# Tree attention: V staged and spread eight heads at a time, K and Q transposes merged into one PSUM tile with one evacuation, normalisation moved one trip earlier and stores moved up to match

A Trainium2 kernel in Tile, reviewed for correctness before it was run.

## The reference

~~~python
import numpy as np
def setup_inputs():
    batch, heads, seq, dim = 8, 12, 512, 64
    depth = int(np.log2(seq))
    return {
        "Q": np.random.randn(batch, heads, seq, dim).astype(np.float32),
        "K": np.random.randn(batch, heads, seq, dim).astype(np.float32),
        "V": np.random.randn(batch, heads, seq, dim).astype(np.float32),
    }
def reference(Q: np.ndarray, K: np.ndarray, V: np.ndarray) -> np.ndarray:
    batch, heads, seq, dim = Q.shape
    scale = 1.0 / np.sqrt(dim)
    mask = np.zeros((seq, seq))
    for i in range(seq):
        mask[i, i] = 1
        parent = i
        while parent > 0:
            parent = (parent - 1) // 2
            mask[i, parent] = 1
    scores = np.einsum('bhqd,bhkd->bhqk', Q, K) * scale
    scores = scores + (1 - mask) * (-1e9)
    weights = np.exp(scores - np.max(scores, axis=-1, keepdims=True))
    weights = weights / (np.sum(weights, axis=-1, keepdims=True) + 1e-10)
    return np.einsum('bhqk,bhkd->bhqd', weights, V).astype(np.float32)
import numpy as _np_drawn
_drawn = setup_inputs
def setup_inputs():
    _np_drawn.random.seed(105976188)
    return _drawn()
~~~

## The kernel before

This version passed the check below.

~~~python
from contextlib import ExitStack
import numpy as np
import ml_dtypes
import concourse.bass as bass
import concourse.tile as tile
from concourse import bass_utils, mybir
from concourse._compat import with_exitstack
CODE = 2048.0
UNITS = (
    ("A", 0), ("B", 0), ("L", 3), ("L", 1), ("A", 3), ("B", 3),
    ("T", 0), ("T", 3), ("T", 2), ("T", 1),
    ("A", 2), ("B", 2), ("L", 0), ("L", 2), ("A", 1), ("B", 1),
)
ROWS = {"T": 0, "L": 32, "A": 64, "B": 96}
TOP = 6
TILE2 = (0, 12, 10, 2)
SELF = (2, 3, 2, 3)
def _psum_unit(u):
    return 9 * (u % 2) + u // 2
def _slot_layout(t):
    found = sorted((_psum_unit(u), ROWS[kind]) for u, (kind, s) in enumerate(UNITS) if s == t)
    return [r for _, r in found], [u for u, _ in found]
def _nodes(u0):
    return np.concatenate(
        [4 * (ROWS[kind] + np.arange(32)) + t for kind, t in UNITS[u0:u0 + 4]]
    )
def _path(n):
    return [1.0 if c == "1" else -1.0 for c in bin(n + 1)[3:]]
def _mask_codes():
    k1 = np.zeros((64, 128), np.float32)
    q1 = np.zeros((64, 4, 128), np.float32)
    k2 = np.zeros((64, 128), np.float32)
    q2 = np.zeros((64, 4, 96), np.float32)
    def key(codes, row, bits, col, node):
        path = _path(node)
        assert len(path) <= bits
        codes[row:row + len(path), col] = np.array(path) * CODE
        codes[row + bits, col] = -len(path) * CODE
    def query(codes, row, bits, col, node):
        path = _path(node)[:bits]
        codes[(slice(row, row + len(path)),) + col] = path
        codes[(row + bits,) + col] = 1.0
    for c, node in enumerate(_nodes(TOP)):
        key(k1, 0, 7, c, node)
    for t in range(4):
        for c, node in enumerate(_nodes(TILE2[t])):
            key(k2, 10 * t, 9, c, node)
        for p in range(128):
            node = 4 * p + t
            query(q1, 0, 7, (t, p), node)
            if p >= 32:
                query(q2, 10 * (SELF[t] if p < 64 else t), 9, (t, p - 32), node)
    both = np.concatenate([k1, q1.reshape(64, -1), k2, q2.reshape(64, -1)], axis=1)
    return np.concatenate([both, both], axis=0)
def _permutations():
    eye = np.eye(128, dtype=np.float32)
    out = [eye]
    for t in range(4):
        out += [eye[:, r:r + 32] for r in _slot_layout(t)[0]]
    return np.concatenate(out, axis=1)
@with_exitstack
def kernel_body(
    ctx: ExitStack,
    tc: tile.TileContext,
    Q: bass.AP,
    K: bass.AP,
    V: bass.AP,
    out: bass.AP,
):
    nc = tc.nc
    B, H, S, D = Q.shape
    P = nc.NUM_PARTITIONS
    assert S == 512 and D == 64 and P == 128 and (B * H) % 4 == 0
    scale = float(1.0 / np.sqrt(D))
    NQ = B * H // 4
    NP = 2 * NQ
    fp32 = mybir.dt.float32
    bf16 = mybir.dt.bfloat16
    AF = mybir.ActivationFunctionType
    ALU = mybir.AluOpType
    Qr = Q.rearrange("b h (p t) d -> p (b h) (t d)", t=4)
    Kr = K.rearrange("b h (p t) d -> p (b h) (t d)", t=4)
    Vr = V.rearrange("b h (p t) d -> p (b h) (t d)", t=4)
    Or = out.rearrange("b h (p t) d -> p (b h) (t d)", t=4)
    const_np = np.concatenate([_permutations(), _mask_codes()], axis=1)
    const_dram = nc.inline_tensor(const_np.astype(ml_dtypes.bfloat16), name="tree_consts")
    ctx.enter_context(tc.manual_schedule())
    consts = ctx.enter_context(tc.tile_pool(name="consts", bufs=1))
    loads = ctx.enter_context(tc.tile_pool(name="loads", bufs=8))
    work = ctx.enter_context(tc.tile_pool(name="work", bufs=4))
    etpool = ctx.enter_context(tc.tile_pool(name="etpool", bufs=3))
    small = ctx.enter_context(tc.tile_pool(name="small", bufs=4))
    opool = ctx.enter_context(tc.tile_pool(name="opool", bufs=9))
    psS = ctx.enter_context(tc.tile_pool(name="psS", bufs=1, space=bass.MemoryType.PSUM))
    psT = ctx.enter_context(tc.tile_pool(name="psT", bufs=1, space=bass.MemoryType.PSUM))
    psO = ctx.enter_context(tc.tile_pool(name="psO", bufs=1, space=bass.MemoryType.PSUM))
    ctile = consts.tile([P, const_np.shape[1]], bf16)
    nc.sync.dma_start(out=ctile[:, :], in_=const_dram.ap())
    ident = ctile[:, 0:128]
    perms = [ctile[:, 128 + 128 * t:256 + 128 * t] for t in range(4)]
    k1code = ctile[:, 640:768]
    q1code = ctile[:, 768:1280]
    k2code = ctile[:, 1280:1408]
    q2code = ctile[:, 1408:1792]
    warm = small.tile([P, 1], fp32, name="warm")
    nc.vector.memset(warm[:, :], 0.0)
    nc.scalar.activation(out=warm[:, :], in_=warm[:, :], func=AF.Exp, scale=scale)
    NV = 3
    NE = 3
    vts, e2s = [], []
    for n in range(NE):
        e2_n = consts.tile([P, 2, 4, 128], bf16, name=f"e2_{n}")
        nc.vector.memset(e2_n[:, :, :, 0:32], 0.0)
        e2s.append(e2_n)
    for n in range(NV):
        vt_n = consts.tile([P, 4, 5, D + 2], bf16, name=f"vt{n}")
        nc.vector.memset(vt_n[:, :, :, D:D + 1], 1.0)
        vts.append(vt_n)
    qsts, ksts, vsts = {}, {}, {}
    qTs, kTs, qps, kps, obs, ets, ofs = {}, {}, {}, {}, {}, {}, {}
    def load_one(name, kept, src, q, parts=1):
        st = loads.tile([P, 4, 4, D], bf16, name=name)
        n = 4 // parts
        for j in range(parts):
            nc.gpsimd.dma_start(
                out=st[:, n * j:n * j + n, :, :].rearrange("p h t d -> p h (t d)"),
                in_=src[:, 4 * q + n * j:4 * q + n * j + n, :],
            )
        kept[q] = st
    def load(q, parts=1):
        load_one("kst", ksts, Kr, q, parts)
        load_one("qst", qsts, Qr, q, parts)
        load_one("vst", vsts, Vr, q)
    def spread_top(q):
        vt, vst = vts[q % NV], vsts[q]
        for j in range(4):
            nc.gpsimd.tensor_copy(
                out=vt[32 * j:32 * j + 32, :, 0, 0:D], in_=vst[0:32, :, UNITS[TOP + j][1], :]
            )
    def spread_leaves(q):
        vt, vst = vts[q % NV], vsts[q]
        for r in range(2):
            p = 64 if r else 0
            nc.vector.tensor_copy(
                out=vt[p:p + 64, :, 1 + r:4 + r:2, 0:D], in_=vst[64:128, :, r:3 + r:2, :]
            )
    def spread_l7(q):
        vt, vst = vts[q % NV], vsts[q]
        def copy(quad, tiles, slots):
            nc.vector.tensor_copy(
                out=vt[32 * quad:32 * quad + 32, :, tiles, 0:D], in_=vst[32:64, :, slots, :]
            )
        copy(0, slice(2, 5, 2), slice(0, 4, 3))
        copy(1, slice(2, 3), slice(2, 3))
        copy(1, slice(4, 5), slice(1, 2))
        copy(2, slice(1, 2), slice(3, 4))
        copy(2, slice(3, 4), slice(0, 1))
        copy(3, slice(1, 4, 2), slice(1, 3))
    def transpose_k(i):
        kp = psT.tile([P, 32, 32], bf16, name="kp")
        kps[i] = kp
        for t in range(4):
            u = _slot_layout(t)[1]
            step = u[1] - u[0]
            for a in range(2):
                if u[2] - u[1] == step:
                    dst = kp[64 * a:64 * a + 64, u[0]:u[3] + 1:step, :]
                else:
                    dst = kp[64 * a:64 * a + 64, u[0]:u[0] + 2 * (u[2] - u[0]), :].rearrange(
                        "p (x y) c -> p x y c", x=2
                    )[:, :, 0:2, :]
                nc.tensor.transpose(
                    out=dst,
                    in_=ksts[i // 2][:, 2 * (i % 2) + a, t, :],
                    identity=perms[t],
                )
    def evac_k(i):
        kT = work.tile([P, 16, 32], bf16, name="kT")
        kTs[i] = kT
        src = kps[i][:, 0:18, :]
        src = bass.AP(
            src.tensor, src.offset, [list(src.ap[0]), [32, 8], [9 * 32, 2], [1, 32]]
        )
        nc.vector.tensor_copy(
            out=kT[:, :, :].rearrange("p (x y) c -> p x y c", y=2), in_=src
        )
    def transpose_q(i):
        qp = psT.tile([P, 4, 128], bf16, name="qp")
        qps[i] = qp
        for t in range(4):
            for a in range(2):
                nc.tensor.transpose(
                    out=qp[64 * a:64 * a + 64, t, :],
                    in_=qsts[i // 2][:, 2 * (i % 2) + a, t, :],
                    identity=ident,
                )
    def evac_q(i):
        qT = work.tile([P, 4, 128], bf16, name="qT")
        qTs[i] = qT
        nc.vector.tensor_copy(out=qT[:, :, :], in_=qps[i][:, :, :])
    def keys(i, a, u):
        return kTs[i][64 * a:64 * a + 64, u:u + 4, :].rearrange("p u c -> p (u c)")
    def scores1(i):
        sp = psS.tile([P, 2, 512], fp32, name="s1")
        for a in range(2):
            nc.tensor.matmul(
                out=sp[:, a, :], lhsT=k1code[64 * a:64 * a + 64, :],
                rhs=q1code[64 * a:64 * a + 64, :], start=True, stop=False,
            )
        for a in range(2):
            nc.tensor.matmul(
                out=sp[:, a, :], lhsT=keys(i, a, TOP),
                rhs=qTs[i][64 * a:64 * a + 64, :, :].rearrange("p t c -> p (t c)"),
                start=False, stop=True,
            )
        et = etpool.tile([P, 2, 4, 128], bf16, name="e1")
        nc.scalar.activation(
            out=et[:, :, :, :].rearrange("p a t c -> p (a t c)"),
            in_=sp[:, :, :].rearrange("p a c -> p (a c)"),
            func=AF.Exp, scale=scale,
        )
        ets[i] = et
    def scores2(i):
        sp = psS.tile([P, 2, 4, 128], fp32, name="s2")
        for a in range(2):
            nc.tensor.matmul(
                out=sp[:, a, :, 32:128], lhsT=k2code[64 * a:64 * a + 64, :],
                rhs=q2code[64 * a:64 * a + 64, :].rearrange("p (t c) -> p t c", t=4),
                start=True, stop=False,
            )
        steps = ((2, 2, 32, 128), (0, 2, 32, 64), (3, 3, 32, 128), (1, 3, 32, 64),
                 (0, 0, 64, 128), (1, 1, 64, 128))
        for t, tile2, lo, hi in steps:
            for a in range(2):
                nc.tensor.matmul(
                    out=sp[:, a, t, lo:hi], lhsT=keys(i, a, TILE2[tile2]),
                    rhs=qTs[i][64 * a:64 * a + 64, t, lo:hi],
                    start=False, stop=(t, tile2) == (1, 1),
                )
        nc.scalar.activation(
            out=e2s[i % NE][:, :, :, 32:128].rearrange("p a t c -> p (a t) c"),
            in_=sp[:, :, :, 32:128].rearrange("p a t c -> p (a t) c"),
            func=AF.Exp, scale=scale,
        )
    def values(i, a):
        hh = 2 * (i % 2) + a
        if a == 0:
            obs[i] = psO.tile([P, 2, 512], fp32, name="ob")
        ob, e1, e2, vt = obs[i], ets[i], e2s[i % NE], vts[(i // 2) % NV]
        def o(t, lo=0, hi=128):
            return ob[lo:hi, a, 65 * t:65 * t + 65]
        for t in range(4):
            nc.tensor.matmul(
                out=o(t), lhsT=e1[:, a, t, :], rhs=vt[:, hh, 0, 0:D + 1],
                start=t == 0, stop=False,
            )
        for t in (2, 3):
            nc.tensor.matmul(
                out=o(t), lhsT=e2[:, a, t, :], rhs=vt[:, hh, 1 + t, 0:D + 1],
                start=False, stop=False,
            )
        for t in (0, 1):
            for lo, tile2 in ((0, SELF[t]), (64, t)):
                nc.tensor.matmul(
                    out=o(t, lo, lo + 64), lhsT=e2[:, a, t, lo:lo + 64],
                    rhs=vt[:, hh, 1 + tile2, 0:D + 1],
                    start=False, stop=t == 1,
                )
    def norm(i):
        q, r = divmod(i, 2)
        if r == 0:
            ofs[q] = opool.tile([P, 4, 4, D], fp32, name="of")
        o4 = obs[i][:, :, 0:260].rearrange("p a (t c) -> p a t c", c=D + 1)
        rec = small.tile([P, 2, 4, 1], fp32, name="rec")
        nc.vector.reciprocal(out=rec[:, :, :, :], in_=o4[:, :, :, D:D + 1])
        nc.vector.tensor_tensor(
            out=ofs[q][:, 2 * r:2 * r + 2, :, :],
            in0=o4[:, :, :, 0:D],
            in1=rec[:, :, :, :].to_broadcast([P, 2, 4, D]),
            op=ALU.mult,
        )
    def store(eng, q, h0=0, n=4):
        eng.dma_start(
            out=Or[:, 4 * q + h0:4 * q + h0 + n, :],
            in_=ofs[q][:, h0:h0 + n, :, :].rearrange("p h t d -> p h (t d)"),
        )
    AHEAD = 6
    BEHIND = 6
    load(0, 2)
    load(1)
    load(2)
    for i in range(2):
        transpose_k(i)
        transpose_q(i)
        evac_k(i)
        evac_q(i)
    spread_top(0)
    spread_leaves(0)
    spread_l7(0)
    loaded, stored = 3, 0
    for i in range(NP + 2):
        q, r = divmod(i, 2)
        if 2 <= i:
            norm(i - 2)
        if i < NP:
            scores1(i)
        if 1 <= i <= NP:
            values(i - 1, 0)
        if i < NP:
            scores2(i)
        if 1 <= i <= NP:
            values(i - 1, 1)
        if i + 2 < NP:
            transpose_k(i + 2)
            transpose_q(i + 2)
            evac_k(i + 2)
            evac_q(i + 2)
        if q + 1 < NQ:
            if r == 0:
                spread_l7(q + 1)
                spread_top(q + 1)
            else:
                spread_leaves(q + 1)
        if loaded < min(NQ, q + 1 + AHEAD):
            load(loaded)
            loaded += 1
        behind = BEHIND if loaded < NQ else 0
        if stored < NQ - 1 and 2 * (stored + behind) + 4 <= i and (r == 1 or loaded == NQ):
            store(nc.gpsimd, stored)
            stored += 1
        if i == NP:
            store(nc.sync, NQ - 1, 0, 2)
    assert loaded == NQ and stored == NQ - 1
    store(nc.sync, NQ - 1, 2, 1)
    store(nc.scalar, NQ - 1, 3, 1)
_INS = ['Q', 'K', 'V']
_OUTS = [((8, 12, 512, 64), 'float32')]
def kernel(**inputs):
    import numpy as _np
    import concourse.bacc as _bacc
    import concourse.tile as _tile
    from concourse import mybir as _mybir
    from concourse.bass_utils import run_bass_kernel_spmd as _run
    nc = _bacc.Bacc("TRN2", target_bir_lowering=False, num_devices=1)
    arrays, args = {}, []
    for name in _INS:
        a = _np.ascontiguousarray(inputs[name])
        if a.dtype.kind in "iu":
            a = a.astype(_np.int64)
        arrays[f"in_{name}_dram"] = a
        args.append(nc.dram_tensor(f"in_{name}_dram", a.shape, _mybir.dt.from_np(a.dtype), kind="ExternalInput").ap())
    for i, (shape, dtype) in enumerate(_OUTS):
        dt = _mybir.dt.from_np(_np.dtype(dtype))
        args.append(nc.dram_tensor(f"out_{i}_dram", shape, dt, kind="ExternalOutput").ap())
    with _tile.TileContext(nc) as tc:
        kernel_body(tc, *args)
    r = _run(nc, [arrays], core_ids=[0])
    got = tuple(r.results[0][f"out_{i}_dram"] for i in range(len(_OUTS)))
    return got[0]
~~~

## The change

The change cuts the number of small VectorE and GpSimd instructions per head. V is staged in eight-head tiles (`vst` in a new `vloads` pool), and each spread copy of the main loop covers all eight heads, with the copies dealt over four trips. Q is transposed through a permutation into the same split unit layout as K, so a single `tensor_copy` evacuates both halves of `kqp`. `norm` follows directly after `values` in the same trip, and the conditions of the stores move up by one trip to match.

~~~diff
--- before.py
+++ after.py
@@ -53,9 +53,9 @@
     both = np.concatenate([k1, q1.reshape(64, -1), k2, q2.reshape(64, -1)], axis=1)
     return np.concatenate([both, both], axis=0)
 def _permutations():
     eye = np.eye(128, dtype=np.float32)
-    out = [eye]
+    out = [eye[:, r:r + 32] for r in (0, 64, 32, 96)]
     for t in range(4):
         out += [eye[:, r:r + 32] for r in _slot_layout(t)[0]]
     return np.concatenate(out, axis=1)
 @with_exitstack
@@ -86,8 +86,9 @@
     const_dram = nc.inline_tensor(const_np.astype(ml_dtypes.bfloat16), name="tree_consts")
     ctx.enter_context(tc.manual_schedule())
     consts = ctx.enter_context(tc.tile_pool(name="consts", bufs=1))
     loads = ctx.enter_context(tc.tile_pool(name="loads", bufs=8))
+    vloads = ctx.enter_context(tc.tile_pool(name="vloads", bufs=5))
     work = ctx.enter_context(tc.tile_pool(name="work", bufs=4))
     etpool = ctx.enter_context(tc.tile_pool(name="etpool", bufs=3))
     small = ctx.enter_context(tc.tile_pool(name="small", bufs=4))
     opool = ctx.enter_context(tc.tile_pool(name="opool", bufs=9))
@@ -95,9 +96,9 @@
     psT = ctx.enter_context(tc.tile_pool(name="psT", bufs=1, space=bass.MemoryType.PSUM))
     psO = ctx.enter_context(tc.tile_pool(name="psO", bufs=1, space=bass.MemoryType.PSUM))
     ctile = consts.tile([P, const_np.shape[1]], bf16)
     nc.sync.dma_start(out=ctile[:, :], in_=const_dram.ap())
-    ident = ctile[:, 0:128]
+    qperm = ctile[:, 0:128]
     perms = [ctile[:, 128 + 128 * t:256 + 128 * t] for t in range(4)]
     k1code = ctile[:, 640:768]
     q1code = ctile[:, 768:1280]
     k2code = ctile[:, 1280:1408]
@@ -112,13 +113,13 @@
         e2_n = consts.tile([P, 2, 4, 128], bf16, name=f"e2_{n}")
         nc.vector.memset(e2_n[:, :, :, 0:32], 0.0)
         e2s.append(e2_n)
     for n in range(NV):
-        vt_n = consts.tile([P, 4, 5, D + 2], bf16, name=f"vt{n}")
+        vt_n = consts.tile([P, 8, 5, D + 2], bf16, name=f"vt{n}")
         nc.vector.memset(vt_n[:, :, :, D:D + 1], 1.0)
         vts.append(vt_n)
     qsts, ksts, vsts = {}, {}, {}
-    qTs, kTs, qps, kps, obs, ets, ofs = {}, {}, {}, {}, {}, {}, {}
+    qTs, kTs, kqps, obs, ets, ofs = {}, {}, {}, {}, {}, {}
     def load_one(name, kept, src, q, parts=1):
         st = loads.tile([P, 4, 4, D], bf16, name=name)
         n = 4 // parts
         for j in range(parts):
@@ -126,79 +127,77 @@
                 out=st[:, n * j:n * j + n, :, :].rearrange("p h t d -> p h (t d)"),
                 in_=src[:, 4 * q + n * j:4 * q + n * j + n, :],
             )
         kept[q] = st
+    def load_v(q):
+        o, half = divmod(q, 2)
+        if half == 0:
+            vsts[o] = vloads.tile([P, 8, 4, D], bf16, name="vst")
+        nc.gpsimd.dma_start(
+            out=vsts[o][:, 4 * half:4 * half + 4, :, :].rearrange("p h t d -> p h (t d)"),
+            in_=Vr[:, 4 * q:4 * q + 4, :],
+        )
     def load(q, parts=1):
         load_one("kst", ksts, Kr, q, parts)
         load_one("qst", qsts, Qr, q, parts)
-        load_one("vst", vsts, Vr, q)
-    def spread_top(q):
-        vt, vst = vts[q % NV], vsts[q]
+        load_v(q)
+    def spread_top(o, h0=0, h1=8):
         for j in range(4):
             nc.gpsimd.tensor_copy(
-                out=vt[32 * j:32 * j + 32, :, 0, 0:D], in_=vst[0:32, :, UNITS[TOP + j][1], :]
-            )
-    def spread_leaves(q):
-        vt, vst = vts[q % NV], vsts[q]
-        for r in range(2):
-            p = 64 if r else 0
-            nc.vector.tensor_copy(
-                out=vt[p:p + 64, :, 1 + r:4 + r:2, 0:D], in_=vst[64:128, :, r:3 + r:2, :]
-            )
-    def spread_l7(q):
-        vt, vst = vts[q % NV], vsts[q]
-        def copy(quad, tiles, slots):
-            nc.vector.tensor_copy(
-                out=vt[32 * quad:32 * quad + 32, :, tiles, 0:D], in_=vst[32:64, :, slots, :]
-            )
-        copy(0, slice(2, 5, 2), slice(0, 4, 3))
-        copy(1, slice(2, 3), slice(2, 3))
-        copy(1, slice(4, 5), slice(1, 2))
-        copy(2, slice(1, 2), slice(3, 4))
-        copy(2, slice(3, 4), slice(0, 1))
-        copy(3, slice(1, 4, 2), slice(1, 3))
-    def transpose_k(i):
-        kp = psT.tile([P, 32, 32], bf16, name="kp")
-        kps[i] = kp
-        for t in range(4):
-            u = _slot_layout(t)[1]
-            step = u[1] - u[0]
-            for a in range(2):
-                if u[2] - u[1] == step:
-                    dst = kp[64 * a:64 * a + 64, u[0]:u[3] + 1:step, :]
-                else:
-                    dst = kp[64 * a:64 * a + 64, u[0]:u[0] + 2 * (u[2] - u[0]), :].rearrange(
-                        "p (x y) c -> p x y c", x=2
-                    )[:, :, 0:2, :]
-                nc.tensor.transpose(
-                    out=dst,
-                    in_=ksts[i // 2][:, 2 * (i % 2) + a, t, :],
-                    identity=perms[t],
-                )
-    def evac_k(i):
-        kT = work.tile([P, 16, 32], bf16, name="kT")
-        kTs[i] = kT
-        src = kps[i][:, 0:18, :]
+                out=vts[o % NV][32 * j:32 * j + 32, h0:h1, 0, 0:D],
+                in_=vsts[o][0:32, h0:h1, UNITS[TOP + j][1], :],
+            )
+    def spread_leaves(o, r, h0=0, h1=8):
+        p = 64 if r else 0
+        nc.vector.tensor_copy(
+            out=vts[o % NV][p:p + 64, h0:h1, 1 + r:4 + r:2, 0:D],
+            in_=vsts[o][64:128, h0:h1, r:3 + r:2, :],
+        )
+    def spread_l7(o, quad, h0=0, h1=8):
+        first, slot, step = ((2, 0, 3), (2, 2, -1), (1, 3, -3), (1, 1, 1))[quad]
+        src = vsts[o][32:64, h0:h1, slot, :]
         src = bass.AP(
-            src.tensor, src.offset, [list(src.ap[0]), [32, 8], [9 * 32, 2], [1, 32]]
+            src.tensor, src.offset, [list(src.ap[0]), list(src.ap[1]), [step * D, 2], [1, D]]
         )
         nc.vector.tensor_copy(
-            out=kT[:, :, :].rearrange("p (x y) c -> p x y c", y=2), in_=src
-        )
-    def transpose_q(i):
-        qp = psT.tile([P, 4, 128], bf16, name="qp")
-        qps[i] = qp
+            out=vts[o % NV][32 * quad:32 * quad + 32, h0:h1, first:first + 3:2, 0:D], in_=src
+        )
+    def transpose_one(dst, i, a, t, units, st, perm):
+        step = units[1] - units[0]
+        if units[2] - units[1] == step:
+            dst = dst[64 * a:64 * a + 64, units[0]:units[3] + 1:step, :]
+        else:
+            gap = units[2] - units[0]
+            dst = dst[64 * a:64 * a + 64, units[0]:units[0] + 2 * gap, :].rearrange(
+                "p (x y) c -> p x y c", x=2
+            )[:, :, 0:2, :]
+        nc.tensor.transpose(
+            out=dst, in_=st[i // 2][:, 2 * (i % 2) + a, t, :], identity=perm
+        )
+    def transpose(i):
+        kqp = psT.tile([P, 2, 32, 32], bf16, name="kqp")
+        kqps[i] = kqp
         for t in range(4):
             for a in range(2):
-                nc.tensor.transpose(
-                    out=qp[64 * a:64 * a + 64, t, :],
-                    in_=qsts[i // 2][:, 2 * (i % 2) + a, t, :],
-                    identity=ident,
+                transpose_one(kqp[:, 0, :, :], i, a, t, _slot_layout(t)[1], ksts, perms[t])
+        for t in range(4):
+            for a in range(2):
+                transpose_one(
+                    kqp[:, 1, :, :], i, a, t, [2 * t, 2 * t + 1, 2 * t + 9, 2 * t + 10],
+                    qsts, qperm,
                 )
-    def evac_q(i):
-        qT = work.tile([P, 4, 128], bf16, name="qT")
-        qTs[i] = qT
-        nc.vector.tensor_copy(out=qT[:, :, :], in_=qps[i][:, :, :])
+    def evac(i):
+        kq = work.tile([P, 2, 16, 32], bf16, name="kq")
+        kTs[i] = kq[:, 0, :, :]
+        qTs[i] = kq[:, 1, :, :].rearrange("p (t u) c -> p t (u c)", t=4)
+        src = kqps[i][:, :, 0:18, :]
+        src = bass.AP(
+            src.tensor, src.offset,
+            [list(src.ap[0]), [1024, 2], [32, 8], [9 * 32, 2], [1, 32]],
+        )
+        nc.vector.tensor_copy(
+            out=kq[:, :, :, :].rearrange("p k (x y) c -> p k x y c", y=2), in_=src
+        )
     def keys(i, a, u):
         return kTs[i][64 * a:64 * a + 64, u:u + 4, :].rearrange("p u c -> p (u c)")
     def scores1(i):
         sp = psS.tile([P, 2, 512], fp32, name="s1")
@@ -242,12 +241,12 @@
             in_=sp[:, :, :, 32:128].rearrange("p a t c -> p (a t) c"),
             func=AF.Exp, scale=scale,
         )
     def values(i, a):
-        hh = 2 * (i % 2) + a
+        hh = 2 * (i % 4) + a
         if a == 0:
             obs[i] = psO.tile([P, 2, 512], fp32, name="ob")
-        ob, e1, e2, vt = obs[i], ets[i], e2s[i % NE], vts[(i // 2) % NV]
+        ob, e1, e2, vt = obs[i], ets[i], e2s[i % NE], vts[(i // 4) % NV]
         def o(t, lo=0, hi=128):
             return ob[lo:hi, a, 65 * t:65 * t + 65]
         for t in range(4):
             nc.tensor.matmul(
@@ -289,47 +288,48 @@
     load(0, 2)
     load(1)
     load(2)
     for i in range(2):
-        transpose_k(i)
-        transpose_q(i)
-        evac_k(i)
-        evac_q(i)
+        transpose(i)
+        evac(i)
     spread_top(0)
-    spread_leaves(0)
-    spread_l7(0)
+    for h in (0, 4):
+        for r in range(2):
+            spread_leaves(0, r, h, h + 4)
+        for j in range(4):
+            spread_l7(0, j, h, h + 4)
     loaded, stored = 3, 0
     for i in range(NP + 2):
         q, r = divmod(i, 2)
-        if 2 <= i:
-            norm(i - 2)
         if i < NP:
             scores1(i)
         if 1 <= i <= NP:
             values(i - 1, 0)
         if i < NP:
             scores2(i)
         if 1 <= i <= NP:
             values(i - 1, 1)
+            norm(i - 1)
         if i + 2 < NP:
-            transpose_k(i + 2)
-            transpose_q(i + 2)
-            evac_k(i + 2)
-            evac_q(i + 2)
-        if q + 1 < NQ:
-            if r == 0:
-                spread_l7(q + 1)
-                spread_top(q + 1)
+            transpose(i + 2)
+            evac(i + 2)
+        o = i // 4 + 1
+        if o < NQ // 2:
+            if i % 4 == 0:
+                spread_top(o)
+            if i % 4 < 2:
+                spread_l7(o, 2 * (i % 4))
+                spread_l7(o, 2 * (i % 4) + 1)
             else:
-                spread_leaves(q + 1)
+                spread_leaves(o, i % 4 - 2)
         if loaded < min(NQ, q + 1 + AHEAD):
             load(loaded)
             loaded += 1
         behind = BEHIND if loaded < NQ else 0
-        if stored < NQ - 1 and 2 * (stored + behind) + 4 <= i and (r == 1 or loaded == NQ):
+        if stored < NQ - 1 and 2 * (stored + behind) + 3 <= i and (r == 1 or loaded == NQ):
             store(nc.gpsimd, stored)
             stored += 1
-        if i == NP:
+        if i == NP - 1:
             store(nc.sync, NQ - 1, 0, 2)
     assert loaded == NQ and stored == NQ - 1
     store(nc.sync, NQ - 1, 2, 1)
     store(nc.scalar, NQ - 1, 3, 1)
~~~

## The check

The check is the build for the chip, then a run in the instruction-level simulator with its race detector on. The run must end, and the outputs must be finite and agree with the reference within bounds. The ways it can end:

A. it passes
B. a data race: two accesses to the same memory (SBUF, PSUM or DRAM) that nothing orders, a PSUM bank conflict among them
C. a semaphore race: a wait that different increments can meet, or an increment or clear that is not ordered with a wait and can change what the wait sees
D. deadlock or hang: instructions wait on each other for ever, whether the build finds the cycle, the simulator stops, or the run times out
E. NaN or inf turns up in an output or on the way
F. wrong values: finite, but they differ from the reference by more than the check allows
G. a read of memory that was never written or still holds another tile's data, or an access out of bounds
H. the build refuses the kernel: no space, an operand or instruction that the hardware rules do not allow, or a check of the builder such as low-precision accumulation
I. the chip stops the program with an error

## The review, before the run

**V staging, the riskiest area.** Tile `vsts[o]` now has two writers, `load_v(2*o)` for heads 0:4 and `load_v(2*o+1)` for heads 4:8. The spreads read all eight heads by default (`h0=0, h1=8`). Octet `o` is spread from trip `i = 4*(o-1)`, so both quads must be loaded earlier in program order.

- Steady state: `load(k)` is issued at trip 2(k-6) once the ramp is over, so quad 2o+1 is issued at trip 4o-10. The spread starts at 4o-4. This is safe.
- Octet 0: the prologue loads quads 0 and 1 before `spread_top(0)`. This is safe.
- Octet 1: the prologue stops at `load(2)`, and `loaded, stored = 3, 0`. In trip 0, `o = i // 4 + 1` is 1, so `spread_top(1)`, `spread_l7(1, 0)` and `spread_l7(1, 1)` run with heads 0:8. Only quad 2, heads 0:4 of `vsts[1]`, has been written. `load(loaded)` for quad 3 stands below the spreads in the same trip.

The framework derives dependencies from code order. It therefore treats the quad-3 DMA as a write after these reads and makes the DMA wait for them; nothing makes the copies wait for the data. `vsts[1]` is the second of five fresh `vloads` slots, so heads 4:8 hold never-written bytes, which the simulator fills with NaN.

The copies put these bytes into `vts[1]`, heads 4:8: tile 0 on all partitions, and the L7 blocks on partitions 0:64. Nothing rewrites them before `values(6)` and `values(7)` use them for heads 12 to 15. The old code read only quad 1 in trip 0, and the prologue had loaded it. Trip 1 is already safe, because quad 3 is issued at the end of trip 0.

**Slots.**
- `vst`, 5 slots: octet o reuses the slot of o-5, last read at trip 4o-21, and is first written at 4o-12 or later. No cycle.
- `kst` and `qst`, 8 slots each: unchanged.
- `vts`, 3 tiles: octet o is written from trip 4o-4; octet o-3 is last read at trip 4o-8. Safe.
- `of`, 9 slots: store q is at trip 2q+15 and slot reuse at 2q+19. Safe.

**PSUM.** `kqp` is 4096 bytes, two banks, replacing one bank each for `kp` and `qp`. With `s1`, `s2` and `ob` at two banks each, the total is eight. K and Q halves each fill exactly one bank, so no transpose crosses a bank. The evacuation reads both banks, which the Trainium skill's "Advanced Engine Details and Errata" allows for one instruction.

**Q layout.** Row blocks (0, 64, 32, 96) land at units 2t, 2t+1, 2t+9, 2t+10. Evacuation maps unit 2x+y from x+9y, giving rows 0, 32, 64, 96 in order. The units written are 0–7 and 9–16, exactly those read.

**L7 patterns.** (first, slot, step) reproduces the old pairs: tiles 2,4 from slots 0,3; 2,4 from 2,1; 1,3 from 3,0; 1,3 from 1,2. Negative steps stay inside the row. A builder objection to them is a small risk.

**Norm and stores.** `norm(i-1)` follows both `values(i-1, ·)` calls, and the next `ob` waits for it. Store q needs i ≥ 2q+3, after `norm(2q+1)` at 2q+2. Store 22 runs at trip 47, so the final assert holds. `i == NP - 1` stores heads 0:2 after `norm(46)`.

**Semaphores and numerics.** There are no hand-written semaphores, and the arithmetic is unchanged. SBUF use is about 130 KiB per partition, so it fits.

**Least trust:** the octet-1 spreads in trip 0, which read heads 4:8 before `load_v(3)`. The remaining doubt is whether the check reports the unwritten read itself or the NaN it carries.

A 2, B 3, C 1, D 2, E 32, F 3, G 53, H 4, I 0

Forecast: G.

## The result

The version read memory that it had not written, or went out of bounds.

~~~text
RuntimeError: Attempt to read data for sbuf tensor vst_121 (id: 21) accessed memory that's partially uninitialized
~~~

## The repair

A later version passed the same check. Against the failing version:

~~~diff
--- before.py
+++ after.py
@@ -287,18 +287,20 @@
     BEHIND = 6
     load(0, 2)
     load(1)
+    spread_top(0, 0, 4)
     load(2)
+    spread_top(0, 4, 8)
+    load(3)
     for i in range(2):
         transpose(i)
         evac(i)
-    spread_top(0)
     for h in (0, 4):
         for r in range(2):
             spread_leaves(0, r, h, h + 4)
         for j in range(4):
             spread_l7(0, j, h, h + 4)
-    loaded, stored = 3, 0
-    for i in range(NP + 2):
+    loaded, stored = 4, 0
+    for i in range(NP + 1):
         q, r = divmod(i, 2)
         if i < NP:
             scores1(i)
~~~

## Which parts matter

Each of these was run through the same check:

- only the part of the repair at lines 290 to 291 (from `load(2)`) of the failing version: passed the check
- only the part of the repair at lines 294 to 294 (from `spread_top(0)`) of the failing version: read memory that it had not written, or went out of bounds ("RuntimeError: Attempt to read data for sbuf tensor vt0_98 (id: 11) accessed memory that's partially uninitialized")

## Why

**The fault.** `load_v` fills one eight-head tile in two halves: an even quad writes heads 0:4 and an odd quad writes heads 4:8. The prologue stops at `load(2)`, so before the loop only heads 0:4 of `vsts[1]` have a writer.

In trip 0, `o = i // 4 + 1` is 1. `spread_top(o)`, `spread_l7(o, 2 * (i % 4))` and `spread_l7(o, 2 * (i % 4) + 1)` therefore read octet 1, with the defaults `h0=0, h1=8`. With `loaded, stored = 3, 0`, quad 3 is loaded by `load(loaded)` in that same trip, below those calls. In code order the copies come before the DMA that writes heads 4:8, so no dependency can make them wait for it. One half written and one half not fits "partially uninitialized", which the message says of `vst_121`.

**Why only this octet.** One load is issued per trip from trip 0 through trip 6, so quads 5, 7 and 9 are issued at trips 2, 4 and 6. The spreads of octets 2, 3 and 4 begin at trips 4, 8 and 12. From quad 10 on, load k falls at trip 2(k-6), which for an odd quad 2o+1 is 4o-10, ahead of 4o-4. Octet 0 has both quads loaded in the prologue. Octet 1 in trip 0 is the only early read, so the tile in the message must be the second `vst` tile; its number was not counted out.

**What removes it.** The part at lines 290 to 291 passed alone. It adds `spread_top(0, 0, 4)`, `spread_top(0, 4, 8)` and `load(3)`. By the code the cure is `load(3)`. It puts the write of heads 4:8 before every spread of octet 1, so the copies wait for the DMA and read real data. This is a cure and does not merely silence the check. The two half `spread_top` calls touch octet 0, which already had its data; in the full repair the first of them moves its half of that work ahead of `load(2)` in GpSimd's order, and in the part run alone `spread_top(0)` repeats both. `load(3)` alone was not run.

**What does not matter to the fault.**
- `loaded, stored = 4, 0` avoids loading quad 3 twice. The passing part left it at 3, so `load(3)` was issued again in trip 0. That rewrote heads 4:8 with the same data and gave quad 3 new `kst` and `qst` tiles, and the check still passed.
- `range(NP + 1)` drops a trip that had become empty. At i = 49 there are no scores, values, norm, spread or load, and store 22 had already gone out at trip 47.
- Removing `spread_top(0)` is sound only because the two half calls replace it. Run alone, the removal failed on `vt0_98`: tile 0 of `vt0` then has no data writer before `spread_top(3)`, only the ones column from the memset, and `values(0, 0)` reads it. That run also still lacked the early quad 3, but it stopped at `vt0` first, so it shows nothing further about `vst`.

**Not settled.** The message does not say whether a GpSimd copy of `spread_top(1)` or a VectorE copy of `spread_l7(1, ...)` made the reported read.

## On a chip

By the code it would do harm: the copies would take whatever bytes the `vst` slot held and place them in tile 0 and, on partitions 0:64, in tiles 2 and 4 of `vts[1]`, heads 4:8, which `values(6)` and `values(7)` use, so heads 12 to 15 would come out wrong, probably with no error raised. This rests on the code order alone; no chip run is shown.

## The review in hindsight

The review found the fault and chose the right letter. The deciding step was counting the start-up separately from the steady state: "the prologue stops at `load(2)`", then trip 0 with `o` equal to 1, then noting that "`load(loaded)` for quad 3 stands below the spreads in the same trip". It also saw that the old code read only quad 1 at that point, which explains why the prologue had been long enough before.

One gap is real though harmless. The review checked octets 0 and 1 and the steady rate "once the ramp is over", but it did not count the ramp between them. Octets 2 to 4 depend on quads 5, 7 and 9, issued at trips 2, 4 and 6 against spreads at 4, 8 and 12. They are safe, but the text did not show it.

The weight left on E reflected doubt about whether the unwritten read or the NaN it carries would be reported. The run settled that: the read itself was refused.

## What to carry to other kernels

When a staging tile grows to hold several loads, recount how many loads the prologue must issue before the first consumer, because the old count was made for the smaller tile. Check the first trips one by one, including the order of load and use inside a single trip; a steady-state lead does not cover the start. Automatic dependencies follow code order, so a read written above its producer is not made to wait for it. When a part of a repair fails on another tile, read it as the first fault met, not as evidence about the original one.
